# A change to a kernel

A Trainium2 kernel in raw Bass. Each change is traced through the code before it is run; then its result is given, and at the end why.

## The inputs

From the reference program:

~~~python
D_MODEL = 1024
BATCH = 1
SEQ = 256
DEPTH = 2
FOX_HEADS = 4
FOX_HEAD_DIM = 64
MOBA_HEADS = 4
MOBA_HEAD_DIM = 64
MOBA_BLOCK = 256
MOBA_TOPK = 3
MOBA_Q_CHUNK = 32
MLA_HEADS = 8
MLA_NOPE_DIM = 64
MLA_ROPE_DIM = 32
MLA_V_DIM = 64
MLA_Q_RANK = 256
MLA_KV_RANK = 128
ROPE_THETA = 10000.0
T5_BUCKETS = 32
T5_MAX_DISTANCE = 128
Q_BLOCK = 128
D_FF = -(-8 * D_MODEL // (3 * 256)) * 256
RMS_EPS = 1e-6
FOX_W = FOX_HEADS * FOX_HEAD_DIM
MOBA_W = MOBA_HEADS * MOBA_HEAD_DIM
MLA_W = MLA_HEADS * MLA_V_DIM
MIX_WIDTH = FOX_W + MOBA_W + MLA_W
IN_SIZES = (FOX_W, FOX_W, FOX_W, FOX_HEADS, MOBA_W, MOBA_W, MOBA_W, MLA_Q_RANK, MLA_KV_RANK, MLA_ROPE_DIM)
IN_WIDTH = 3 * FOX_W + FOX_HEADS + 3 * MOBA_W + MLA_Q_RANK + MLA_KV_RANK + MLA_ROPE_DIM
DEPTH_2 = 4
CHUNK = 64
N_MIXERS = 3
NORM_EPS = 1e-6
N_SUBLAYER_NORMS = 6
HG_EXPAND = 128
HG_HEADS = D_MODEL // HG_EXPAND
HG_F_DIM = HG_HEADS * HG_EXPAND
HG_V_DIM = D_MODEL // HG_HEADS
HG_BLOCK = 16
HG_MID = HG_BLOCK // 2
def setup_inputs(seed=0):
    out = dict(first_inputs(seed))
    for name, value in second_inputs(seed + 1).items():
        if name != "x":
            out[name + "_2"] = value
    return out
def setup_inputs(seed=0):
    import zlib
    import numpy as np
    out = dict(_drawn_inputs(seed))
    spreads = {}
    factors = {}
    for name, (base, spread) in spreads.items():
        noise = np.random.default_rng([zlib.crc32(name.encode()), seed]).standard_normal(out[name].shape)
        drawn = base * np.exp(spread * noise) if base else spread * noise
        out[name] = __import__('jax').numpy.asarray(drawn.astype(out[name].dtype))
    for name, factor in factors.items():
        out[name] = (out[name] * factor).astype(out[name].dtype)
    return out
~~~

## The kernel

This version passes the check below. Parts that the changes do not touch are left out, as marked.

~~~python
from contextlib import ExitStack, contextmanager
import numpy as np
import concourse.bass as bass
from concourse import mybir
F32 = mybir.dt.float32
F32R = mybir.dt.float32r
U32 = mybir.dt.uint32
ALU = mybir.AluOpType
ACT = mybir.ActivationFunctionType
AXX = mybir.AxisListType.X
P = 128
S = 256
# ... lines 13 to 99 left out
    def step(self, name, sem=None, by=1):
        sem = sem or self.own
        key = sem.name
        self.count[key] = self.count.get(key, 0) + by
        if name:
            self.table[name] = (sem, self.count[key], tuple(i for i, _, _ in self.loops))
        return by
# ... lines 107 to 110 left out
    def at(self, name, back=0):
        if name not in self.table:
            return 1
        sem, value, where = self.table[name]
        mine = {i: reg for i, reg, _ in self.loops}
        for i in where:
            if i not in mine:
                value += (self.trips[i] - 1) * self.per.get((i, sem.name), 0)
        if back:
            value -= back * self.per.get((self.loops[-1][0], sem.name), 0)
        for i in where:
            if i in mine:
                value = mine[i] * self.per.get((i, sem.name), 0) + value
        return value
# ... lines 125 to 134 left out
        before, r, n = dict(self.count), self.r, self.n
# ... lines 136 to 145 left out
def program(nc, A, out, table, per, trips):
    ctx = ExitStack()
    with ctx:
# ... lines 149 to 151 left out
        xn = sb("xn", [P, NT, D])
        tmp = sb("tmp", [P, D])
# ... lines 154 to 158 left out
        h_hi, h_lo = (h_both[:, :, i, :] for i in range(2))
# ... lines 160 to 169 left out
        at = [0]
# ... lines 171 to 190 left out
        vector_step, gpsimd_step = sem("vector_step"), sem("gpsimd_step")
# ... lines 192 to 224 left out
        rot = [xn[:, i // 2, 512 + (i % 2) * 256:768 + (i % 2) * 256] for i in range(4)]
# ... lines 226 to 233 left out
        osb = xn
        at[0] = 0
# ... lines 236 to 239 left out
        osq, hd = (tmp[:, i * 512:i * 512 + 512].rearrange("p (a b) -> p a b", a=2) for i in range(2))
# ... lines 241 to 251 left out
        ho = xn
        at[0] = 0
# ... lines 254 to 261 left out
        o_hi = [a_hi[:, 0:2, :]] + [h_hi[:, 2 * u:2 * u + 2, :] for u in range(1, 4)]
        o_lo = [a_lo[:, 0:2, :]] + [h_lo[:, 2 * u:2 * u + 2, :] for u in range(1, 4)]
# ... lines 264 to 266 left out
        do = xn
        at[0] = 0
        band = m([4, S + P])
        pu = m([4, NT, CH])
        def pooled_parts(g):
            if g == POOL_ORDER[0]:
                return a_hi[:, 0:2, :], a_lo[:, 0:2, :]
            return h_hi[:, 2 * g:2 * g + 2, :], h_lo[:, 2 * g:2 * g + 2, :]
        rows_c, ident_c = tmp[:, 0:P], tmp[:, P:P + 8]
        bucket = tmp[:, 3 * P:3 * P + T5_W]
        rows_v, rows_w = (xn[:, 1, i * P:i * P + P] for i in range(2))
# ... lines 278 to 303 left out
        def part_of(p):
            return 2 if unscaled(p) or modulated(p) else 4
        def modulated(p):
            return p in ("F0", "M1", "F1")
# ... lines 308 to 311 left out
        inverse_row = xn[:, 0, 0:S]
        inverse_diagonal = xn[:, 1, 0:S]
        gate_scaled = xn[:, 0, 2 * S:4 * S]
        low_part = xn[:, 1, 2 * S:4 * S]
# ... lines 316 to 449 left out
        def _(pe):
# ... lines 451 to 465 left out
            def stationary(o, name, ready=None, kt=KD, halfway=None):
                hi, lo = unit()
                for c in range(2):
                    if halfway and c:
                        halfway()
                    for k in range(kt):
# ... lines 472 to 474 left out
                        mm = mm3(o[:, c * S:c * S + S], hi[:, s], lo[:, s], h_hi[:, k, :], h_lo[:, k, :],
                                 k == 0, k == kt - 1)
                mm.then_inc(unit_multiplied, st.step(name, unit_multiplied))
            def stationary_wide(banks, name, halfway=None):
                hi, lo = unit()
                for c in range(2):
                    if halfway and c:
                        halfway()
                    for k in range(KD):
                        s = slice(k * CH + c * P, k * CH + c * P + P)
                        pe.matmul(B[banks[c]], hi[:, s], h_both[:, k, :, :].rearrange("p a b -> p (a b)"), start=k == 0, stop=False)
                        mm = pe.matmul(B[banks[c]][:, 0:S], lo[:, s], h_hi[:, k, :], start=False, stop=k == KD - 1)
# ... lines 487 to 534 left out
            def turned_input(p, t, g):
                pe.wait_ge(vector_step, st.at(f"{input_of[p]}.x{t}.{g}"))
                for k in range(4 * g, 4 * g + 4):
                    mm = pe.transpose(turned_bank(p, t, k), x[:, t, k * P:k * P + P], ident[:, :])
                    if k % 2:
                        mm.then_inc(tensor_step, st.step(f"{p}.tr{t}.{k // 2}"))
# ... lines 541 to 559 left out
            def transposes(p, src, t, name="xn"):
                for k in range(KD):
                    n = part_of(p)
                    if name == "xn" and k % 4 == 0:
                        pe.wait_ge(vector_step, st.at(f"{p}.xn{t}.{k // 4}"))
# ... lines 565 to 567 left out
                    if k % n == n - 1:
                        mm.then_inc(tensor_step, st.step(f"{p}.tr{t}.{k // n}"))
            def first_pair(p, works, turned=False):
                if modulated(p):
                    transposes(p, xn, 0)
# ... lines 573 to 576 left out
                    transposes(p, xn, 1)
# ... lines 578 to 587 left out
                else:
                    units = []
                    if not turned:
                        transposes(p, xn, 0)
                    for i, (work, name) in enumerate(works):
                        units.append(unit())
                        work(units[i], 0, p if i == 0 else None)
                        if i == 0 and not turned:
                            transposes(p, xn, 1)
# ... lines 597 to 599 left out
            def by_tokens(o, n):
                def work(w, t, ready, part=None, ks=range(KD)):
                    hi, lo = w
                    out = o[:, t * n:t * n + n]
                    for k in ks:
# ... lines 605 to 607 left out
                        if part == "rounded":
                            pe.matmul(out, h_hi[:, k, rows_of], hi[:, s], start=k == 0, stop=False)
                            mm = pe.matmul(out, h_lo[:, k, rows_of], hi[:, s], start=False, stop=False)
                        elif part == "rest":
                            mm = pe.matmul(out, h_hi[:, k, rows_of], lo[:, s], start=False, stop=k == KD - 1)
                        else:
                            mm = mm3(out, h_hi[:, k, rows_of], h_lo[:, k, rows_of], hi[:, s], lo[:, s], k == 0, k == KD - 1)
                    return mm
                return work
            def stationary_half(o, w, c, name=None):
                hi, lo = w
                for k in range(KD):
                    s = slice(k * CH + c * P, k * CH + c * P + P)
                    mm = mm3(o[:, c * S:c * S + S], hi[:, s], lo[:, s], h_hi[:, k, :], h_lo[:, k, :], k == 0, k == KD - 1)
                if name:
                    mm.then_inc(unit_multiplied, st.step(name, unit_multiplied))
            def moving_half(o, w, t, name=None):
                hi, lo = w
                for k in range(KD):
                    s = slice(k * CH, k * CH + CH)
                    mm = mm3(o[:, t * CH:t * CH + CH], h_hi[:, k, t * P:t * P + P], h_lo[:, k, t * P:t * P + P],
# ... lines 629 to 631 left out
            def ffn(p, after=lambda c: None):
# ... lines 633 to 664 left out
                for c in range(2):
                    for t in range(NT):
                        mm = pe.transpose(B[6][:, c * S + t * P:c * S + t * P + P],
                                          tmp[:, 2 * S + t * CH + c * P:2 * S + t * CH + c * P + P], ident[:, :])
# ... lines 669 to 688 left out
                into_y_pair(p, (f"{p}.last.down", f"{p}.end.down"), ((a_hi, a_lo), (h_hi, h_lo)), False, True,
                            last_inputs)
            def mixer1(l):
# ... lines 692 to 696 left out
                def at(e):
                    st.r = first + MIX_LOADS[l].index(e)
                first_pair(p, ((by_tokens(B[0], CH), f"{p}.c_q"), (by_tokens(B[1], CH), f"{p}.c_kv")), l == 0)
                at("v_f")
                moving([[(B[2 + t][:, 0:CH + 4], CH + 4)] for t in range(NT)], f"{p}.v_f", CH + 4, h_hi, h_lo, KD, CH + 4)
# ... lines 702 to 794 left out
                def out_unit(w, u, t):
                    return into_y_tile(t, *w, h_hi[:, 2 * u:2 * u + 2, :], h_lo[:, 2 * u:2 * u + 2, :], u == 0, False)
# ... lines 797 to 860 left out
                into_y_pair(p, (f"{p}.out3", f"{p}.out1"), [(h_hi[:, 2 * u:2 * u + 2, :], h_lo[:, 2 * u:2 * u + 2, :]) for u in (3, 1)],
# ... lines 862 to 871 left out
            def hgrn(p):
# ... lines 873 to 876 left out
                def moving_unit(u, e, c, halfway=None):
                    if c:
                        pe.wait_ge(st.sem_of(f"{p}.{e}{c - 1}.ev"), st.at(f"{p}.{e}{c - 1}.ev"))
                    moving([[(B[u][:, t * CH:t * CH + CH], CH)] for t in range(NT)], f"{p}.{e}{c}", CH, h_hi, h_lo, KD, CH, halfway)
                def scores(c):
# ... lines 882 to 889 left out
                    for h in range(2):
                        for t in range(NT):
                            ts = slice(t * P, t * P + P)
                            mm = pe.matmul(B[bi][:, (2 * h + t) * P:(2 * h + t) * P + P], k_r[c % 2][:, h, ts],
                                           q_r[c % 2][:, h, ts], start=True, stop=True)
# ... lines 895 to 912 left out
                def state_product(c):
# ... lines 914 to 916 left out
                    for h in range(2):
                        hh = 2 * c + h
                        mm = pe.matmul(B[bs][:, 2 * P + h * P:2 * P + h * P + P], ksT[:, h, :],
                                       hv[:, 0, hh * P:hh * P + P], start=True, stop=True)
                    mm.then_inc(tensor_step, st.step(f"{p}.s{c}"))
                def outputs(c):
                    bo = 1 if c == 3 else 5
                    pe.wait_ge(vector_step, st.at(f"{p}.atm{c}"))
                    for t in range(NT):
                        if t:
                            pe.wait_ge(vector_step, st.at(f"{p}.S0{c}"))
                        for h in range(2):
                            hh = 2 * c + h
                            o = B[bo][:, (2 * t + h) * P:(2 * t + h) * P + P]
                            mm = pe.matmul(o, atm[:, 2 * h + t, :], hv[:, t, hh * P:hh * P + P], start=True, stop=t == 0)
# ... lines 932 to 934 left out
                def turn(g):
# ... lines 936 to 940 left out
                    for t in range(NT):
# ... lines 942 to 944 left out
                        mm.then_inc(tensor_step, st.step(f"{p}o.tr{t}.{g}"))
                def out_pair(u):
# ... lines 947 to 951 left out
                    into_y_pair(p, (f"{p}.out{u}", f"{p}.out{u + 1}"),
                                [(h_hi[:, 2 * v:2 * v + 2, :], h_lo[:, 2 * v:2 * v + 2, :]) for v in (u, u + 1)],
# ... lines 954 to 1070 left out
            def pooling(p):
# ... lines 1072 to 1080 left out
                tokens = lambda u: moving([[(B[u][:, t * CH:t * CH + CH], CH)] for t in range(NT)], f"{p}.p{u}", CH, h_hi, h_lo, KD, CH)
# ... lines 1082 to 1087 left out
                for g in POOL_ORDER:
# ... lines 1089 to 1096 left out
                    if g != POOL_ORDER[-1]:
                        mm.then_inc(tensor_step, st.step(f"{p}o.tr{g}"))
                g = POOL_ORDER[-1]
                mm.then_inc(unit_multiplied, st.step(f"{p}o.tr{g}", unit_multiplied))
                for n in (0, 2):
                    pair = POOL_ORDER[n:n + 2]
                    into_y_pair(p, [f"{p}.out{v}" for v in pair],
                                [(h_hi[:, 2 * v:2 * v + 2, :], h_lo[:, 2 * v:2 * v + 2, :]) for v in pair], n == 0, n == 2,
# ... lines 1105 to 1120 left out
            sum_columns("M0.direct", early_raw[0], B[3], col[:, C_C + EARLY_DIRECT:C_C + EARLY_DIRECT + 1])
            pe.wait_ge(t5_loaded, st.at("t5.loaded"))
            columns("L0", 43, 2, rows)
            pe.wait_ge(vector_step, st.at("M0.part.1"))
            bias_rows()
            for t in range(NT):
                pe.wait_ge(scalar_step, st.at(f"M0.xn{t}"))
                for k in range(KD):
                    mm = pe.transpose(B[4 + 2 * t + k // 4][:, (k % 4) * P:(k % 4) * P + P], xn[:, t, k * P:k * P + P], ident[:, :])
                    if k % 4 == 3:
                        mm.then_inc(tensor_step, st.step(f"M0.tr{t}.{k // 4}"))
# ... lines 1132 to 1134 left out
            for g in range(2):
                pe.wait_ge(early_summed, len(EARLY_SUMMED) + g)
                sum_columns(f"M0.cols0.{g}", acc, B[2 - g], which=[k + 4 * g for k in (0, 1, 2, 3, 8, 9, 10, 11)])
            pe.wait_ge(vector_step, st.at("M0.ada0.1"))
# ... lines 1139 to 1159 left out
            pe.wait_ge(vector_step, st.at("M1.ada0"))
# ... lines 1161 to 1168 left out
        def _(act):
# ... lines 1170 to 1178 left out
            def square(name, i, src):
                st.apart()
                act.drain()
# ... lines 1182 to 1186 left out
                    hi(lead)
                    to_h(p, 0)
                    act.wait_ge(st.sem_of(f"{post}.y1"), st.at(f"{post}.y1"))
                    square(f"{post}.psq1", 5, Yt[:, 1, :])
                    act.wait_ge(vector_step, st.at(f"{prev}0.1"))
                    square(f"{p}.sq0", 0, x[:, 0, :])
                    hi(lead)
                    to_h(p, 1)
                    act.wait_ge(vector_step, st.at(f"{prev}1.1"))
                    square(f"{p}.sq1", 1, x[:, 1, :])
                    return
                for t in range(NT):
                    if post:
                        act.wait_ge(st.sem_of(f"{post}.y{t}"), st.at(f"{post}.y{t}"))
                        square(f"{post}.psq{t}", 4 + t, Yt[:, t, :])
                    if lead and t == 0:
                        hi(lead)
                    if p and (t == 0 or not post):
                        act.wait_ge(vector_step, st.at(f"{prev}{t}"))
                        square(f"{p}.sq{t}", t, x[:, t, :])
                if p:
                    to_h(p, 0)
                    if post:
                        act.wait_ge(vector_step, st.at(f"{prev}1"))
                        square(f"{p}.sq1", 1, x[:, 1, :])
                    if p[0] == "F":
                        hi(lead)
                    to_h(p, 1)
            def by_token(out, bank):
                for t in range(NT):
                    mm = act.activation(out[:, t, :], bank[:, t * CH:t * CH + CH], ACT.Identity, scale=stat[:, 2, t:t + 1])
                return mm
            def move_inverse(p, out, bank):
                act.wait_ge(tensor_step, st.at(f"{p}.inverse"))
                copy(out, bank[:, 0:S]).then_inc(scalar_step, st.step(f"{p}.inverse.ev"))
            def to_h(p, t, a=None, b=None):
                a, b = gains(p) if a is None else (a, b)
                n = part_of(p)
                for g in range(KD // n):
                    act.wait_ge(tensor_step, st.at(f"{p}.tr{t}.{g}"))
                    if p == "M0":
                        act.wait_ge(vector_step, st.at(f"M0.ada0.{g}"))
# ... lines 1229 to 1234 stand in the diff
                    for c in range(2):
                        mm = copy(low_part[:, c * S:c * S + S], B[banks[c]][:, S:2 * S])
                    mm.then_inc(scalar_step, st.step(f"{p}.{tag}.{which}_low"))
                def body(tag, prev, before=True):
                    if before:
                        hi(2 * D)
                        hi(KD * CH)
                    act.wait_ge(unit_multiplied, st.at(f"{p}.{tag}.gate"))
                    if folded(p) and before:
                        move_low(p, tag, "gate", GATE_BANKS)
                        act.wait_ge(vector_step, st.at(f"{p}.{tag}.scaled"))
                        act.activation(tmp[:, 0:2 * S], gate_scaled, ACT.Silu).then_inc(scalar_step, st.step(f"{p}.{tag}.silu"))
                    elif folded(p):
                        act.wait_ge(gpsimd_step, st.at(f"{p}.rs"))
                        for t in range(NT):
                            mm = act.activation(tmp[:, t * S:t * S + S], B[0][:, t * S:t * S + S], ACT.Silu, scale=stat[:, 2, t:t + 1])
                        mm.then_inc(scalar_step, st.step(f"{p}.{tag}.silu"))
                    else:
                        act.activation(tmp[:, 0:2 * S], B[0], ACT.Silu).then_inc(scalar_step, st.step(f"{p}.{tag}.silu"))
                    hi(KD * CH)
                    if folded(p) and not before:
                        act.wait_ge(tensor_step, st.at(f"{p}.inverse"))
                        copy(inverse_row, B[2][:, 0:S]).then_inc(scalar_step, st.step(f"{p}.inverse.ev"))
                    if wide(p, tag):
                        act.wait_ge(unit_multiplied, st.at(f"{p}.{tag}.up"))
                        move_low(p, tag, "up", UP_BANKS)
                    act.wait_ge(vector_step, st.at(f"{p}.{tag}.mul"))
                    if before:
                        act.wait_ge(unit_multiplied, st.at(f"{p}.{tag}.down"))
                    else:
                        act.wait_ge(tensor_step, st.at(f"{p}.{tag}.turned"))
                    act.activation(a_hi[:, 0:2, :].rearrange("p a b -> p (a b)"), tmp[:, 2 * S:4 * S] if before else B[6], ACT.Copy)\
                        .then_inc(scalar_step, st.step(f"{p}.{tag}.ahi"))
                body("first", None, False)
                body("second", "first")
                after(1)
                if jobs_of(p):
                    prev = "second"
                    for c, tag in enumerate(chunks_of(p), 2):
                        body(tag, prev)
                        after(c)
                        prev = tag
# ... lines 1277 to 1283 left out
                act.activation(tmp[:, 0:2 * S], gate_scaled if folded(p) else B[0], ACT.Silu).then_inc(scalar_step, st.step(f"{p}.last.silu"))
                hi(2 * D)
                act.wait_ge(vector_step, st.at(f"{p}.last.mul"))
                act.activation(h_hi[:, 0:2, :], shape3(tmp[:, 2 * S:4 * S], 2), ACT.Copy)\
# ... lines 1288 to 1297 left out
            def mixer1(l):
# ... lines 1299 to 1329 left out
                i.then_inc(scalar_step, st.step(f"{p}.latT.hh"))
# ... lines 1331 to 1368 left out
                def group_to_h(kind):
# ... lines 1370 to 1372 left out
                    for k in range(a // P, b // P):
                        i = act.activation(h_hi[:, k, :], B[group_banks(kind)[(k - a // P) // 2]][:, (k % 2) * S:(k % 2) * S + S],
# ... lines 1375 to 1410 left out
            def hgrn(p):
# ... lines 1412 to 1460 left out
                def turned(g):
                    for t in range(NT):
                        act.wait_ge(tensor_step, st.at(f"{p}o.tr{t}.{g}"))
                        for k in range(4 * g, 4 * g + 4):
                            i = act.activation(h_hi[:, k, t * P:t * P + P], B[hgrn_bank(t, g)][:, (k % 4) * P:(k % 4) * P + P],
                                               ACT.Identity, scale=col[:, C_GN + int(p[0]) // 3:C_GN + int(p[0]) // 3 + 1])
                        i.then_inc(scalar_step, st.step(f"{p}o.hh{t}.{g}"))
# ... lines 1468 to 1487 left out
            def diff(p):
# ... lines 1489 to 1507 left out
                def squares(u):
# ... lines 1509 to 1512 left out
                    act.activation(tmp[:, 0:2 * S], B[3], ACT.Square).then_inc(scalar_step, st.step(f"{p}.osq{u}"))
# ... lines 1514 to 1548 left out
            def pooling(p):
# ... lines 1550 to 1570 left out
                for g in POOL_ORDER:
                    act.wait_ge(st.sem_of(f"{p}o.tr{g}"), st.at(f"{p}o.tr{g}"))
                    for k in (2 * g, 2 * g + 1):
                        i = act.activation(h_hi[:, k, :], B[g][:, (k % 2) * S:(k % 2) * S + S], ACT.Identity,
                                           scale=col[:, C_PSCALE + k:C_PSCALE + k + 1])
                    i.then_inc(scalar_step, st.step(f"{p}o.hh{g}"))
# ... lines 1577 to 1588 left out
            for t in range(NT):
                square(f"M0.sq{t}", t, x[:, t, :])
            for t in range(NT):
                act.wait_ge(gpsimd_step, st.at(f"M0.rs{t}"))
                act.activation(xn[:, t, :], x[:, t, :], ACT.Identity, scale=stat[:, 2, t:t + 1]).then_inc(scalar_step, st.step(f"M0.xn{t}"))
# ... lines 1594 to 1598 left out
            to_h("M0", 0)
            hi(LEAD)
            to_h("M0", 1)
# ... lines 1602 to 1618 left out
            boundary("M0", "F0", "M0.x", LEAD)
            ffn("F0", LEAD, between_chunks)
            act.wait_ge(vector_step, st.at("M1.ada0"))
# ... lines 1622 to 1636 left out
        def _(dve):
# ... lines 1638 to 1640 left out
            def lo_part(a, b):
                s = st.n % RING
                return dve.tensor_tensor(w_lo[s][:, a:b], raw[st.r % RING][:, a:b], w_hi[s][:, a:b].bitcast(F32), ALU.subtract)
# ... lines 1644 to 1650 left out
            def lo(n):
                dve.wait_ge(unit_rounded, st.units(st.n + 1, 1))
                s = st.n % RING
                dve.tensor_tensor(w_lo[s][:, 0:n], raw[st.r % RING][:, 0:n], w_hi[s][:, 0:n].bitcast(F32),
                                          ALU.subtract).then_inc(unit_split, st.step("", unit_split))
                st.r += 1
                st.n += 1
            def ts(o, i, a, b, op0=ALU.mult, op1=ALU.add):
                return dve.tensor_scalar(o, i, a, b, op0, op1) if b is not None else \
                    dve.tensor_scalar(o, i, a, None, op0)
# ... lines 1661 to 1664 left out
            def pre(p, t):
                dve.wait_ge(gpsimd_step, st.at(f"{p}.rs{t}"))
                for g in range(2):
                    ts(xn[:, t, g * 512:g * 512 + 512], x[:, t, g * 512:g * 512 + 512], stat[:, 2, t:t + 1], None)\
                        .then_inc(vector_step, st.step(f"{p}.xn{t}.{g}"))
            def boundary(done, p, n=0, factor=1.0, lead=0):
                def post_norm(t):
# ... lines 1672 to 1675 left out
                    dve.scalar_tensor_tensor(tmp[:, :], Yt[:, t, :], stat[:, 2, 4 + t:5 + t], post[n][:, :],
                                             ALU.mult, ALU.mult)
                    dve.drain()
                    dve.scalar_tensor_tensor(x[:, t, :], tmp[:, :], factor, x[:, t, :], ALU.mult, ALU.add)\
                        .then_inc(vector_step, st.step(f"{done}.x{t}"))
                def post_norm_halves(t):
                    dve.wait_ge(gpsimd_step, st.at(f"{done}.prs{t}"))
                    dve.wait_ge(st.sem_of(f"{done}.post"), st.at(f"{done}.post"))
                    if t:
                        dve.wait_ge(vector_step, st.at(f"{done}.x0"))
                    for g in range(2):
                        s = slice(g * 512, g * 512 + 512)
                        dve.scalar_tensor_tensor(tmp[:, s], Yt[:, t, s], stat[:, 2, 4 + t:5 + t], post[n][:, s],
                                                 ALU.mult, ALU.mult)
                        dve.drain()
                        dve.scalar_tensor_tensor(x[:, t, s], tmp[:, s], factor, x[:, t, s], ALU.mult, ALU.add)\
                            .then_inc(vector_step, st.step(f"{done}.x{t}.{g}"))
                    st.alias(f"{done}.x{t}", f"{done}.x{t}.1")
                if unscaled(p):
                    post_norm_halves(0)
                    to_h(p, 0)
                    lo_first(p, lead)
                    post_norm_halves(1)
                    to_h(p, 1)
                    lo_second(lead)
                    return
                post_norm(0)
                if modulated(p):
                    lo_first(p, lead)
                    pre(p, 0)
                    post_norm(1)
                    to_h(p, 0)
                    lo_second(lead)
                    pre(p, 1)
                    to_h(p, 1)
                    return
                if p:
                    pre(p, 0)
                post_norm(1)
                if p:
                    dve.wait_ge(vector_step, st.at(f"{done}.x1"))
                    to_h(p, 0)
                    pre(p, 1)
                    lo(lead)
                    to_h(p, 1)
            def to_h(p, t, a=None, b=None):
                a, b = gains(p) if a is None else (a, b)
                for g in range(KD // part_of(p)):
                    to_h_part(p, t, g, a, b)
# ... lines 1725 to 1743 stand in the diff
                    i.then_inc(vector_step, st.step(f"{p}.h{t}.{g}"))
            def ffn(p, lead, after=lambda c: None):
                def jobs(place):
                    for n, (what, i) in enumerate(jobs_of(p).get(place, ()), job_number(p, place, 0) or 0):
                        dve.wait_ge(job_loaded[n % RING], 16 * (n // RING + 1))
                        if n:
                            dve.wait_ge(job_summed, n)
                        v = job_raw[n % RING]
                        if what == "gate":
                            o = acc[:, D:2 * D]
                            dve.scalar_tensor_tensor(o, v[:, 0:D], col[:, C_C + 2 * i:C_C + 2 * i + 1], o, ALU.mult, ALU.add)\
                                .then_inc(vector_step, st.step(f"{p}.even{i}"))
                            dve.wait_ge(vector_step, st.at(f"{p}.even{i}"))
                            dve.scalar_tensor_tensor(o, v[:, D:2 * D], col[:, C_C + 2 * i + 1:C_C + 2 * i + 2], o, ALU.mult, ALU.add)\
                                .then_inc(job_summed, st.step(f"{p}.acc2", job_summed))
                        else:
                            o = acc if what else acc_next
                            if i == 0:
                                dve.wait_ge(bias_loaded, st.at(f"M1.bias{what}"))
                            dve.scalar_tensor_tensor(o, v, col[:, C_C + i:C_C + i + 1], o, ALU.mult, ALU.add)\
                                .then_inc(job_summed, st.step(f"M1.acc{what}", job_summed))
                def join(tag, which, banks):
                    dve.wait_ge(scalar_step, st.at(f"{p}.{tag}.{which}_low"))
                    for c in range(2):
                        s = slice(c * S, c * S + S)
                        i = tt(gate_scaled[:, s], B[banks[c]][:, 0:S], low_part[:, s], ALU.add)
                    i.then_inc(vector_step, st.step(f"{p}.{tag}.{which}_joined"))
                    dve.wait_ge(vector_step, st.at(f"{p}.{tag}.{which}_joined"))
                def scaled(tag):
                    if folded(p):
                        dve.wait_ge(unit_multiplied, st.at(f"{p}.{tag}.gate"))
                        if tag == "second":
                            dve.wait_ge(scalar_step, st.at(f"{p}.inverse.ev"))
                        if wide(p, tag):
                            join(tag, "gate", GATE_BANKS)
                        tt(shape3(gate_scaled, 2), shape3(gate_scaled if wide(p, tag) else B[0], 2),
                           inverse_row.unsqueeze(1).to_broadcast([P, 2, S]), ALU.mult)\
                            .then_inc(vector_step, st.step(f"{p}.{tag}.scaled"))
                def body(tag, prev, before=True, c=0):
                    if before:
                        lo(2 * D)
                        scaled(tag)
# ... lines 1786 to 1793 left out
                    tt(tmp[:, 2 * S:4 * S], tmp[:, 0:2 * S], gate_scaled if wide(p, tag) else B[1], ALU.mult)\
# ... lines 1795 to 1800 left out
                    tt(flat(a_lo[:, 0:2, :]), tmp[:, 2 * S:4 * S] if before else B[6], flat(a_hi[:, 0:2, :].bitcast(F32)), ALU.subtract)\
# ... lines 1802 to 1821 left out
                tt(tmp[:, 2 * S:4 * S], tmp[:, 0:2 * S], B[1], ALU.mult)\
                    .then_inc(vector_step, st.step(f"{p}.last.mul"))
                dve.wait_ge(scalar_step, st.at(f"{p}.last.ahi"))
                tt(h_lo[:, 0:2, :], shape3(tmp[:, 2 * S:4 * S], 2), h_hi[:, 0:2, :].bitcast(F32), ALU.subtract)\
# ... lines 1826 to 1855 left out
            def first_mac(k):
# ... lines 1857 to 1859 left out
                i = dve.scalar_tensor_tensor(acc, v, c, acc, ALU.mult, ALU.add) if k else ts(acc, v, c, None)
                i.then_inc(unit_split, st.step("M0.ring", unit_split))
                st.r += 1
            def early_mac(i):
# ... lines 1864 to 1867 left out
                else:
                    dve.wait_ge(unit_split, st.at("M0.ring"))
# ... lines 1870 to 1876 left out
            def direct_part():
                dve.wait_ge(scalar_step, st.at("L0.col"))
                dve.wait_ge(tensor_step, st.at("M0.direct"))
                tt(col[:, C_PART:C_PART + KD], B[3][:, 0:KD], col[:, C_BIAS:C_BIAS + KD], ALU.add).then_inc(vector_step, st.step("M0.part.0"))
                dve.scalar_tensor_tensor(col[:, C_PART + KD:C_PART + 2 * KD], B[3][:, KD:2 * KD], 1.0,
                                         col[:, C_BIAS + KD:C_BIAS + 2 * KD], ALU.add, ALU.add).then_inc(vector_step, st.step("M0.part.1"))
            def first_half_modulation(g):
                dve.wait_ge(vector_step, st.at("M0.part.1"))
                dve.wait_ge(tensor_step, st.at(f"M0.cols0.{g}"))
# ... lines 1886 to 1888 left out
                dve.drain()
                tt(col[:, s(C_MIXA)], col[:, s(C_PART + KD)], col[:, s(C_MIX)], ALU.mult).then_inc(vector_step, st.step(f"M0.ada0.{g}"))
            def first_modulation(l):
                dve.wait_ge(scalar_step, st.at(f"L{l}.col"))
                dve.wait_ge(tensor_step, st.at(f"M{l}.cols0"))
                ts(col[:, C_MIXB:C_MIXB + KD], B[3][:, 0:KD], 1.0, None)
                dve.scalar_tensor_tensor(col[:, C_MIXA:C_MIXA + KD], B[3][:, KD:2 * KD], 1.0, col[:, C_MIX:C_MIX + KD],
                                         ALU.add, ALU.mult).then_inc(vector_step, st.step(f"M{l}.ada0"))
# ... lines 1897 to 1902 left out
            def mixer1(l):
                p = f"M{l}"
                first = st.r - 2
                def at(e):
                    st.r = first + MIX_LOADS[l].index(e)
# ... lines 1908 to 1917 left out
                heads = lambda dst, b, name: (
                    ts(dst[0:HD, 0:4:2, :], shape3(b[0:HD, :], 2), 1.0, None),
                    ts(dst[HD:P, 1:4:2, :], shape3(b[HD:P, :], 2), 1.0, None).then_inc(vector_step, st.step(name)))
# ... lines 1921 to 1924 left out
                for t in range(NT):
                    ts(lat[:, t, 0:CH], lat[:, t, 0:CH], stat[:, 2, 2 * t:2 * t + 1], None)
                    ts(lat[:, t, CH:CH + P], lat[:, t, CH:CH + P], stat[:, 2, 2 * t + 1:2 * t + 2], None).then_inc(vector_step, st.step(f"{p}.latn{t}"))
                mac_of(1)
                lo_of("uq")
                dve.wait_ge(scalar_step, st.at(f"{p}.latT.hh"))
                for k in range(3):
                    i = dve.scalar_tensor_tensor(a_lo[:, k, :], B[4 + k // 2][:, (k % 2) * S:(k % 2) * S + S],
                                                 col[:, C_QLAT + k:C_QLAT + k + 1], a_hi[:, k, :].bitcast(F32),
                                                 ALU.mult, ALU.subtract)
# ... lines 1935 to 1939 left out
                ts(qlat[:, 1, :, :].rearrange("p h d -> p (h d)")[:, 0:512], B[3], 1.0, None).then_inc(vector_step, st.step(f"{p}.uq.ev1"))
                lo_of("k_f")
                for c in range(2):
                    dve.wait_ge(unit_multiplied, st.at(f"{p}.ukv{c}"))
                    for t in range(NT):
                        v = B[[(0, 4), (5, 1)][c][t]].rearrange("p (h d) -> p h d", h=4)
                        ts(klat[:, t, 4 * c:4 * c + 4, 0:HD], v[:, :, 0:HD], 1.0, None)
                        ts(vc[:, t, c * CH:c * CH + CH].rearrange("p (h d) -> p h d", h=4), v[:, :, HD:P], 1.0, None).then_inc(vector_step, st.step(f"{p}.ukv{c}.ev"))
# ... lines 1948 to 1965 left out
                def move_keys(g):
                    dve.wait_ge(tensor_step, st.at(f"{p}.ctk{g}"))
                    ts(kcT[0:MLA_QK, 2 * g:2 * g + 2, :], shape3(B[7][0:MLA_QK, :], 2), 1.0, None).then_inc(vector_step, st.step(f"{p}.ck{g}"))
# ... lines 1969 to 1977 left out
                def normed(kind):
                    n, a, b = GROUPS[kind]
                    dve.wait_ge(gpsimd_step, st.at(f"{p}.ors.{kind}"))
                    for t in range(NT):
                        ts(osb[:, t, a:b], osb[:, t, a:b], stat[:, 2, 3 * t + n:3 * t + n + 1], None).then_inc(vector_step, st.step(f"{p}.on.{kind}"))
                def group_to_h(kind):
                    n, a, b = GROUPS[kind]
                    dve.wait_ge(scalar_step, st.at(f"{p}.ohh.{kind}"))
                    for k in range(a // P, b // P):
                        i = dve.scalar_tensor_tensor(h_lo[:, k, :], B[group_banks(kind)[(k - a // P) // 2]][:, (k % 2) * S:(k % 2) * S + S],
                                                     col[:, C_GROUP + k:C_GROUP + k + 1], h_hi[:, k, :].bitcast(F32), ALU.mult, ALU.subtract)
                    i.then_inc(vector_step, st.step(f"{p}.oh.{kind}"))
                for s in range(19):
# ... lines 1991 to 2024 left out
                    elif s == 12:
                        dve.wait_ge(tensor_step, st.at(f"{p}.cols1"))
                        ts(col[:, C_FFNB:C_FFNB + KD], B[4][:, 0:KD], 1.0, None).then_inc(vector_step, st.step(f"{p}.ada1"))
# ... lines 2028 to 2049 left out
            def hgrn(p):
# ... lines 2051 to 2054 left out
                def forget(c):
# ... lines 2056 to 2062 left out
                    for h in range(2):
                        k = 2 * c + h + 8 * layer
                        ts(hf[:, h, :], hf[:, h, :], col[:, C_OML + k:C_OML + k + 1], col[:, C_LBV + k:C_LBV + k + 1]).then_inc(vector_step, st.step(f"{p}.f{c}.{h}"))
                    dve.wait_ge(vector_step, st.at(f"{p}.f{c}.1"))
                    ts(flat(hk), flat(hf), -1.0, 1.0).then_inc(vector_step, st.step(f"{p}.k{c}"))
                    follow()
                def sums_of(c):
# ... lines 2070 to 2076 left out
                    ts(ends[:, :, 1:NHB + 1], flat(hb)[:, HB - 1:2 * S:HB].rearrange("p (a b) -> p a b", a=4), 1.0, None)\
                        .then_inc(vector_step, st.step(f"{p}.ends{c}"))
                    tt(blocks(hd), blocks(hb), blocks(hb)[:, :, HB // 2:HB // 2 + 1].to_broadcast(full), ALU.subtract)
# ... lines 2080 to 2085 left out
                    tt(gaps.rearrange("p a (i j) -> p a i j", i=NHB), after.unsqueeze(3).to_broadcast(grid),
                       after.unsqueeze(2).to_broadcast(grid), ALU.subtract).then_inc(vector_step, st.step(f"{p}.gaps{c}"))
                    tt(blocks(hl), blocks(hb)[:, :, HB - 1:HB].to_broadcast(full), blocks(hb), ALU.subtract)
                    dve.wait_ge(vector_step, st.at(f"{p}.gaps{c}"))
                    ts(flat(gaps), flat(gaps), 0.0, None, ALU.min).then_inc(vector_step, st.step(f"{p}.dl{c}"))
# ... lines 2091 to 2122 left out
                def state(c):
# ... lines 2124 to 2126 left out
                    ts(flat(S0), B[3 if c == 3 else 7][:, 2 * P:4 * P], 1.0, None).then_inc(vector_step, st.step(f"{p}.S0{c}"))
                def heads_of(c):
                    return ho[:, :, c * CH:c * CH + CH].rearrange("p t (h d) -> p t h d", h=2)
                def gated(c):
# ... lines 2131 to 2135 left out
                    ts(hstat[:, 4:8], hstat[:, 0:4], 1.0 / P, EPS).then_inc(vector_step, st.step(f"{p}.oms{c}"))
# ... lines 2137 to 2147 left out
                def turned(g):
                    gn = col[:, C_GN + layer:C_GN + layer + 1]
                    for t in range(NT):
                        dve.wait_ge(scalar_step, st.at(f"{p}o.hh{t}.{g}"))
                        for k in range(4 * g, 4 * g + 4):
                            i = dve.scalar_tensor_tensor(h_lo[:, k, t * P:t * P + P], B[hgrn_bank(t, g)][:, (k % 4) * P:(k % 4) * P + P],
                                                         gn, h_hi[:, k, t * P:t * P + P].bitcast(F32), ALU.mult, ALU.subtract)
# ... lines 2155 to 2183 left out
            def diff(p):
                dve.wait_ge(vectors_loaded, st.at(f"{p}.const"))
                for h in range(DIFF_H):
                    ts(dbias[:, h, :], cdist, -(2.0 ** (-8.0 * (h + 1) / DIFF_H)), None)
# ... lines 2188 to 2208 left out
                tt(lam2[:, 4:5], lam2[:, 3:4], lam2[:, 2:3], ALU.subtract)
                ts(col[:, C_SUBS:C_SUBS + 1], col[:, C_SUBLN:C_SUBLN + 1], 1.0 - lam_init, None)
                dve.drain()
                ts(lam2[:, 5:6], lam2[:, 4:5], -lam_init, None, ALU.add)
# ... lines 2213 to 2223 left out
                def combine(j):
# ... lines 2225 to 2230 left out
                    dve.drain()
                    ts(dt1[:, j % 2, 0:w], dp[:, (i + 1) % 4, 0:w], dstat[:, 2, i + 1:i + 2], lam2[:, 5:6],
                       ALU.mult, ALU.mult)
                    dve.drain()
                    dve.scalar_tensor_tensor(dw[:, j % 2, 0:w], dp[:, i % 4, 0:w], dstat[:, 2, i:i + 1],
                                                     dt1[:, j % 2, 0:w], ALU.mult, ALU.add).then_inc(vector_step, st.step(f"{p}.w{j}"))
                def sums(u):
                    dve.wait_ge(scalar_step, st.at(f"{p}.osq{u}"))
                    dve.tensor_reduce(dstat[:, 3, 8 * u:8 * u + 4], tmp[:, 0:2 * S].rearrange("p (a b) -> p a b", a=4), AXX, ALU.add)\
# ... lines 2240 to 2245 left out
                def to_out(u):
                    dve.wait_ge(scalar_step, st.at(f"{p}.ohh{u}"))
                    dve.scalar_tensor_tensor(o_lo[u], shape3(B[(7, 7, 0, 1)[u]], 2), col[:, C_SUBS:C_SUBS + 1],
                                             o_hi[u].bitcast(F32), ALU.mult, ALU.subtract).then_inc(vector_step, st.step(f"{p}.oh{u}"))
# ... lines 2250 to 2276 left out
            def pooling(p):
                def to_group(g):
                    dve.wait_ge(scalar_step, st.at(f"{p}.pth{g}"))
                    hi, low = pooled_parts(g)
                    tt(low, shape3(B[g], 2), hi.bitcast(F32), ALU.subtract)\
                        .then_inc(vector_step, st.step(f"{p}.pt{g}"))
                def to_out(g):
                    dve.wait_ge(scalar_step, st.at(f"{p}o.hh{g}"))
                    for k in (2 * g, 2 * g + 1):
                        i = dve.scalar_tensor_tensor(h_lo[:, k, :], B[g][:, (k % 2) * S:(k % 2) * S + S],
                                                     col[:, C_PSCALE + k:C_PSCALE + k + 1],
                                                     h_hi[:, k, :].bitcast(F32), ALU.mult, ALU.subtract)
# ... lines 2289 to 2305 left out
            mx, sm = xn[:, 0, 0:8], xn[:, 0, 8:16]
            def lower_bounds_in():
                dve.wait_ge(scalar_step, st.at("W.col"))
                tt(mx, lb(0), lb(1), ALU.max)
                for i in (2, 3):
                    dve.drain()
                    tt(mx, mx, lb(i), ALU.max)
                dve.drain()
                for i in range(4):
                    tt(lb(i), lb(i), mx, ALU.subtract).then_inc(vector_step, st.step("lb.in"))
            def lower_bounds():
                dve.wait_ge(scalar_step, st.at("lb.exp"))
                tt(sm, lb(0), lb(1), ALU.add)
                for i in (2, 3):
                    dve.drain()
                    tt(sm, sm, lb(i), ALU.add)
                dve.drain()
                dve.reciprocal(mx, sm)
                dve.drain()
                for i in range(4):
                    tt(lb(i), lb(i), mx, ALU.mult)
                dve.drain()
                tt(sm, lb(0), lb(1), ALU.add)
                dve.drain()
                tt(sm, sm, lb(2), ALU.add)
                dve.drain()
                tt(sm, sm, lb(3), ALU.add)
                dve.drain()
                v = lambda i: col[:, C_LBV + 8 * i:C_LBV + 8 * i + 8]
                tt(v(0), lb(0), lb(0), ALU.subtract)
                tt(v(1), sm, lb(0), ALU.subtract)
                dve.drain()
                ts(col[:, C_OML:C_OML + 16], col[:, C_LBV:C_LBV + 16], -1.0, 1.0)
# ... lines 2339 to 2345 left out
            lo_first("M0", LEAD)
            to_h_part("M0", 0, 0)
            first_half_modulation(1)
            lo_second(LEAD)
            to_h_part("M0", 0, 1)
            lo(LEAD)
            to_h("M0", 1)
# ... lines 2353 to 2356 left out
                    lower_bounds()
                    gate_gain("F0", post[1], "F0.rows2", "F0.gain")
                elif c == 9:
                    first_modulation(1)
            def gate_of_last(c):
                if c == 7:
                    gate_gain("F1", post[1], "F1.rows2", "F1.gain")
            mixer1(0)
            boundary("M0", "F0", 0, 1.0, LEAD)
            ffn("F0", LEAD, between_chunks)
            boundary("F0", "M1", 1, 1.0, LEAD)
            mixer1(1)
            boundary("M1", "F1", 0, 1.0, LEAD)
            ffn("F1", LEAD, gate_of_last)
            boundary("F1", names[0], 1, 1.0, LEAD)
            for s, p in enumerate(names):
                more = s + 1 < len(names)
                if p[1] == "m":
                    (hgrn, diff, pooling)[int(p[0]) % 3](p)
                else:
                    ffn(p, LEAD if more else 0)
                boundary(p, names[s + 1] if more else None, s % 2, 1.0 if p[1] == "m" else 0.5, LEAD if more else 0)
        @block.gpsimd
        def _(pool):
            st = steps(pool, gpsimd_step)
            def rms(name, after, i0, i1, n, i2=1):
                pool.wait_ge(scalar_step, st.at(after))
                st.apart()
                a = slice(i0, i1, i2)
                pool.tensor_scalar(stat[:, 1, a], stat[:, 0, a], 1.0 / n, EPS, ALU.mult, ALU.add).then_inc(gpsimd_step, st.step(f"{name}.ms"))
                pool.wait_ge(gpsimd_step, st.at(f"{name}.ms"))
                st.apart()
                pool.tensor_tensor(stat[:, 2, a], stat[:, 1, a], half_power[:, 0:(i1 - i0 + i2 - 1) // i2],
                                           ALU.pow).then_inc(gpsimd_step, st.step(name))
            def folded_rms(post, t):
                pool.wait_ge(scalar_step, st.at(f"{post}.psq{t}"))
                i = 4 + t
                pool.tensor_scalar(stat[:, 1, i:i + 1], stat[:, 0, i:i + 1], 1.0 / D, stat[:, 3, t:t + 1], ALU.mult, ALU.add)\
                    .then_inc(gpsimd_step, st.step(f"{post}.prs{t}.ms"))
                pool.wait_ge(gpsimd_step, st.at(f"{post}.prs{t}.ms"))
                pool.tensor_tensor(stat[:, 2, i:i + 1], stat[:, 1, i:i + 1], half_power[:, 0:1], ALU.pow)\
                    .then_inc(gpsimd_step, st.step(f"{post}.prs{t}"))
# ... lines 2399 to 2408 stand in the diff
                    if folded(post):
                        folded_rms(post, t)
                    elif post:
                        rms(f"{post}.prs{t}", f"{post}.psq{t}", 4 + t, 5 + t, D)
                    if p and not unscaled(p) and not (modulated(p) and t):
                        rms(f"{p}.rs{t}", f"{p}.sq{t}", t, t + 1, D)
                if modulated(p):
                    unshifted(p, 0)
                    rms(f"{p}.rs1", f"{p}.sq1", 1, 2, D)
                    unshifted(p, 1)
                if unscaled(p):
                    rms(f"{p}.rs", f"{p}.sq1", 0, 2, D)
                    pool.wait_ge(gpsimd_step, st.at(f"{p}.rs"))
                    for t in range(NT):
                        d = pool.tensor_scalar(inverse_diagonal[:, t * P:t * P + P], ident[:, :], stat[:, 2, t:t + 1], 0.0, ALU.mult, ALU.add)
                    d.then_inc(gpsimd_step, st.step(f"{p}.diagonal"))
                    pool.tensor_scalar(stat[:, 3, 0:2], stat[:, 1, 0:2], EPS, 0.0, ALU.mult, ALU.add).then_inc(gpsimd_step, st.step(f"{p}.eps"))
                    pool.wait_ge(gpsimd_step, st.at(f"{p}.eps"))
            def acc_bias(third, l, o):
                pool.memset(o, 0.0).then_inc(gpsimd_step, st.step(f"M{l}.zero{third}"))
                pool.wait_ge(gpsimd_step, st.at(f"M{l}.zero{third}"))
                pool.dma_start(o[0:1, :], A["b_ada"][l:l + 1, third * ADA_W:third * ADA_W + ADA_W])\
                    .then_inc(bias_loaded, st.step(f"M{l}.bias{third}", bias_loaded, 16))
            def vec(t, l):
                return t[l:l + 1, :].rearrange("a (k p) -> (a k) p", p=P)
            def group_norm(p, kind):
                n, a, b = GROUPS[kind]
                both = slice(n, n + 4, 3)
                pool.wait_ge(scalar_step, st.at(f"{p}.osq.{kind}1"))
                st.apart()
                pool.tensor_scalar(stat[:, 1, both], stat[:, 0, both], 1.0 / (b - a), EPS, ALU.mult, ALU.add)\
                    .then_inc(gpsimd_step, st.step(f"{p}.oms.{kind}"))
                pool.wait_ge(gpsimd_step, st.at(f"{p}.oms.{kind}"))
                st.apart()
                pool.tensor_tensor(stat[:, 2, both], stat[:, 1, both], half_power[:, 0:2], ALU.pow)\
                    .then_inc(gpsimd_step, st.step(f"{p}.ors.{kind}"))
            def mixer1(l):
                p = f"M{l}"
                if l == 0:
                    pool.wait_ge(tensor_step, st.at("M0.cols0.1"))
                    acc_bias(1, 0, acc)
# ... lines 2450 to 2470 left out
                for h in range(2):
                    c = SUM_ROWS[h]
                    pool.tensor_tensor(logf[:, :, c:c + 33:32], ft[:, 0, :, h:4:2], ft[:, 1, :, h:4:2], ALU.subtract)\
# ... lines 2474 to 2479 left out
                for tag, v, heads in (("q", qlat, MLA_H), ("k", None, 1)):
# ... lines 2481 to 2495 left out
                    pool.tensor_tensor(o1, r[0], r[1], ALU.subtract)
# ... lines 2497 to 2590 left out
            boundary(None, "M0")
# ... lines 2592 to 2604 left out
            gain_row("M0", 0, 0)
# ... lines 2606 to 2608 left out
            boundary("M0", "F0")
            pool.wait_ge(vector_step, st.at("M0.x1"))
# ... lines 2611 to 2670 left out
~~~

## The check

Each version is built for the chip and then run in the instruction-level simulator with its race detector on. The run must end, and the outputs must be finite and agree with the reference within bounds. A version can fail by a data race, a semaphore race, a deadlock, NaN or inf, wrong values, a read of memory that it has not written, or a refusal by the build. The simulator fills memory that was never written with NaN and refuses most reads of bytes that still belong to an earlier tile.

## Change 1, to the kernel above

~~~diff
--- before.py
+++ after.py
@@ -1229,6 +1229,8 @@
                     for k in range(n * g, n * g + n):
                         i = act.activation(h_hi[:, k, t * P:t * P + P], turned_bank(p, t, k), ACT.Identity,
                                            scale=a(k), bias=b(k) if b else 0.0)
+                        if modulated(p) and k == 2 * g:
+                            i.then_inc(scalar_step, st.step(f"{p}.he{t}.{g}"))
                     i.then_inc(scalar_step, st.step(f"{p}.hh{t}.{g}"))
             def ffn(p, lead, after=lambda c: None):
                 def move_low(p, tag, which, banks):
@@ -1725,19 +1727,30 @@
             def to_h_part(p, t, g, a=None, b=None):
                     a, b = gains(p) if a is None else (a, b)
                     n = part_of(p)
-                    dve.wait_ge(scalar_step, st.at(f"{p}.hh{t}.{g}"))
                     part = lambda k: turned_bank(p, t, k)
                     if modulated(p):
+                        k = 2 * g + 1
+                        dve.wait_ge(tensor_step, st.at(f"{p}.tr{t}.{g}"))
+                        if p == "M0":
+                            dve.wait_ge(vector_step, st.at(f"M0.ada0.{g}"))
+                        ts(tmp[:, k * P:k * P + P], part(k), a(k), b(k))
+                        dve.wait_ge(scalar_step, st.at(f"{p}.hh{t}.{g}"))
+                        dve.drain()
+                        dve.tensor_tensor(h_lo[:, k, t * P:t * P + P], tmp[:, k * P:k * P + P],
+                                          h_hi[:, k, t * P:t * P + P].bitcast(F32), ALU.subtract)
                         dve.wait_ge(gpsimd_step, st.at(f"{p}.unshifted{t}.{g}"))
-                    elif b:
+                        k = 2 * g
+                        dve.scalar_tensor_tensor(h_lo[:, k, t * P:t * P + P], part(k), a(k), xn[:, t, k * P:k * P + P], ALU.mult, ALU.subtract)\
+                            .then_inc(vector_step, st.step(f"{p}.h{t}.{g}"))
+                        return
+                    dve.wait_ge(scalar_step, st.at(f"{p}.hh{t}.{g}"))
+                    if b:
                         for k in range(n * g, n * g + n):
                             ts(tmp[:, k * P:k * P + P], part(k), a(k), b(k))
                         dve.drain()
                     for k in range(n * g, n * g + n):
                         o, h = h_lo[:, k, t * P:t * P + P], h_hi[:, k, t * P:t * P + P].bitcast(F32)
-                        if modulated(p):
-                            i = dve.scalar_tensor_tensor(o, part(k), a(k), xn[:, t, k * P:k * P + P], ALU.mult, ALU.subtract)
-                        elif b:
+                        if b:
                             i = dve.tensor_tensor(o, tmp[:, k * P:k * P + P], h, ALU.subtract)
                         else:
                             i = dve.scalar_tensor_tensor(o, part(k), a(k), h, ALU.mult, ALU.subtract)
@@ -2399,10 +2412,10 @@
             def unshifted(p, t):
                 _, b = gains(p)
                 for g in range(4):
-                    pool.wait_ge(scalar_step, st.at(f"{p}.hh{t}.{g}"))
-                    for k in (2 * g, 2 * g + 1):
-                        i = pool.tensor_scalar(xn[:, t, k * P:k * P + P], h_hi[:, k, t * P:t * P + P].bitcast(F32), b(k), 0.0,
-                                               ALU.subtract, ALU.add)
+                    pool.wait_ge(scalar_step, st.at(f"{p}.he{t}.{g}"))
+                    k = 2 * g
+                    i = pool.tensor_scalar(xn[:, t, k * P:k * P + P], h_hi[:, k, t * P:t * P + P].bitcast(F32), b(k), 0.0,
+                                           ALU.subtract, ALU.add)
                     i.then_inc(gpsimd_step, st.step(f"{p}.unshifted{t}.{g}"))
             def boundary(post, p):
                 for t in range(NT):
~~~

### Trace

1. Diff, hunk by hunk.
 - ACT `to_h`: for `modulated(p)`, the first activation of each pair (`k == 2 * g`) also increments `scalar_step` under the new name `{p}.he{t}.{g}`.
 - DVE `to_h_part`: the modulated path now computes the odd `k` itself. It waits for `tr{t}.{g}`, writes `tmp[:, k*P:k*P+P]` from the PSUM tile `part(k)`, waits for `hh`, drains, and subtracts `h_hi`. The even `k` keeps the `xn` route after `unshifted`. The unmodulated path loses only its modulated branches.
 - Pool `unshifted`: waits for `he` instead of `hh` and rewrites only `xn` of the even `k`.

2. Which p and which trips? `modulated` is `p in ("F0", "M1", "F1")`, and `part_of` gives 2 there, so `KD // 2` = 4 groups. g=0 holds k=0,1; g=1 holds k=2,3; g=3 holds k=6,7. In ACT, `k == 2 * g` hits the first of the two on every trip. The second activation carries `hh`. Each group therefore makes two increments, `he` then `hh`, in ACT program order, both counted through `st.step`. The name `he` is registered by the same code that increments it. The nested `if p == "M0"` in DVE can never be true, because M0 is not modulated.

3. Is the Pool's earlier start safe? It reads `h_hi[:, 2g, ...]`, whose writer is exactly the activation carrying `he`. It overwrites `xn[:, t, 2g*P:...]`, which PE read for its transpose; ACT waited on `tr{t}.{g}` before that activation, so the transpose of the pair is complete. Only the even slice is written, and DVE reads only that slice after `unshifted{t}.{g}`. The reduced coverage matches its reader.

4. Do both results have the right value? Odd k: `part*a + b - h_hi`, through `tmp`. Even k: `part*a - (h_hi - b)`. Both are the low part of `part*a + b`. For the odd k, `dve.drain()` stands between the write of `tmp` and its read, and `hh` covers `h_hi`. The final `h{t}.{g}` increment sits on the even instruction, with the odd one issued earlier on the same queue. Between them stands the `unshifted` wait, which says nothing about the odd instruction's completion. The VectorE page of the Trainium skill describes a pipeline that empties before the next op starts, and the removed code likewise put one increment on the last of two. No wrong value follows from this.

5. Are `a(k)` and `b(k)` ready when DVE reads them without `hh`? For M1, `ada0` is written by DVE itself in `first_modulation(1)`, called in `between_chunks` at c == 9, before `boundary("F0", "M1", ...)`. For F0 the printed `C_FFNB` write is in mixer1 at s == 12. The post-norm `dve.drain()` calls of the boundary lie in between. No stale scalar is apparent; the definition of `gains` is left out.

6. Who else is reading the PSUM tile at that time? Removed from the front of the modulated path: `dve.wait_ge(scalar_step, st.at(f"{p}.hh{t}.{g}"))`. It made DVE read `part` only after ACT had finished both tiles of the pair. Now the first DVE read is
 `ts(tmp[:, k * P:k * P + P], part(k), a(k), b(k))`
 behind only `dve.wait_ge(tensor_step, st.at(f"{p}.tr{t}.{g}"))`. ACT waits for the same `tr{t}.{g}`, then runs `act.activation(h_hi[:, k, ...], turned_bank(p, t, k), ...)` for k=2g and k=2g+1. `part` is that same `turned_bank(p, t, k)`.
 At g=0, t=0: `tr0.0` releases both engines. ACT reads k=0, then k=1; DVE reads k=1. Nothing orders DVE's read of k=1 against ACT's read of k=1, and these are the very same bytes, hence the same bank and all four quadrants. A separate bank for each k would not separate them.
 g=2 (k=4,5) and g=3, t=1 (k=6,7) repeat this.

7. Does read against read matter? The PSUM page of the Trainium skill states that two engines reading one bank and quadrant together raise a collision, ScalarE read with VectorE read included, and that colliding reads mostly return wrong data. The hardware does not arbitrate. Could another wait close it? DVE reaches g=0 of t=0 after `post_norm(1)`, so ACT may often be ahead by then, but no semaphore says so. At g=1, DVE has waited for `hh0.0` and `unshifted0.0`, which cover only the preceding pair. At t=1, `pre(p, 1)` is followed by `to_h(p, 1)`, and PE's `tr1.0` releases both engines together. The overlap is then the likely case. The question stays open against the code: a PSUM bank conflict.

8. A second place: `tmp`. In the modulated boundary, `post_norm(1)` ends with `scalar_tensor_tensor(x[:, t, :], tmp[:, :], ...)`, reading all 1024 columns, and `to_h(p, 0)` follows. Its first instruction now writes `tmp[:, 128:256]`. Is that write ordered behind the read?
 - `tr0.0` depends on `xn0.0`, produced by `pre(p, 0)` before `post_norm(1)`, so it orders nothing here.
 - The new `dve.drain()` comes after the write.
 - The plain branch has `dve.wait_ge(vector_step, st.at(f"{done}.x1"))` before its `to_h`, and `post_norm_halves` waits for `x0` before it rewrites `tmp`. The modulated branch has neither at this point.
 The Trainium skill does not say that a write after a read on DVE needs a semaphore; its measured hazard is read after write. This remains a possible second race, weaker than step 7.

9. Does reuse of `tmp` between t=0 and t=1 hold? The slice for k=1, read at t=0 g=0, is followed by the drains of g=1, 2 and 3 before it is rewritten at t=1. The slice for k=7, read at t=0 g=3, is followed by the t=1 drains of g=0 to 2. Both are ordered. Later ACT writes of `tmp` in the FFN wait for `gate`, which needs the finished h. The code of M1 is partly left out, so other users of `tmp` inside it stay open.

10. Could there be a deadlock from the new order? DVE waits on `tr`, then `hh`, then `unshifted`. ACT needs only `tr` on the printed lines, and Pool needs `he`. None of the three waits for the current `h{t}.{g}` inside the group. No cycle appears, and the operands are legal: Pool touches SBUF only, and DVE has one PSUM input.

11. Weighing. The arithmetic, names and counts are in order. What was lost with the removed `hh` wait is the separation of ACT and DVE on one PSUM bank; both are now released by the same transpose increment and read the same tile. That is ranked first, with the unguarded rewrite of `tmp` after `post_norm(1)` behind it. Both belong to the same class. The remaining doubt is whether the check counts two reads of a bank as a conflict, and whether ACT happens to stay ahead. The forecast is a race report, most likely the PSUM bank conflict at the first modulated boundary.

Verdict before the run: it fails with a data race (chance of passing: 27 in 100).

### Result

The version failed with a data race.

~~~text
PsumBankConflict: PSUM bank conflict (core 0): DVE READ(B2) and the earlier Activation READ(B2) both use PSUM bank 2, partitions 0-31, and nothing orders them: the earlier instruction is Activation instruction #152 and engine DVE is only synchronized with Activation instructions through #150.
Prior Instruction I-13442 : ACT Activation out=[dt.float32r@h_both_set+512:[[4096, 128], [1, 128]]] in=[dt.float32@B2_set+128:[[512, 128], [1, 128]], dt.float32@col_set+65:[[278, 128], [1, 1]], dt.float32@col_set+57:[[278, 128], [1, 1]], 0] func=ActivationFunctionType.Identity  update:S[scalar_step]++1
Current Instruction I-16261 : DVE TensorScalarPtr wait:S[tensor_step]>=76 out=[dt.float32@tmp_set+128:[[1024, 128], [1, 128]]] in=[dt.float32@B2_set+128:[[512, 128], [1, 128]], dt.float32@col_set+57:[[278, 128], [1, 1]], dt.float32@col_set+65:[[278, 128], [1, 1]]] op0=AluOpType.mult reverse0=False op1=AluOpType.add reverse1=False apply_transpose=False is_tensor_scalar_addr=False is_scalar_tensor_tensor=False is_tensor_tensor_scan=False negate_second_output=False 
~~~

## Trying a fix

Step 6 found it: `tr{t}.{g}` (`tensor_step` 76) releases DVE's `ts` on B2 before Activation #152, the `hh` activation. DVE is synchronized only through #150. The `hh` wait must precede that read. Step 8's unguarded `tmp` rewrite gets the plain branch's `x1` wait.

~~~diff
--- before.py
+++ after.py
@@ -1707,4 +1707,5 @@
                     pre(p, 0)
                     post_norm(1)
+                    dve.wait_ge(vector_step, st.at(f"{done}.x1"))
                     to_h(p, 0)
                     lo_second(lead)
@@ -1731,9 +1732,8 @@
                     if modulated(p):
                         k = 2 * g + 1
-                        dve.wait_ge(tensor_step, st.at(f"{p}.tr{t}.{g}"))
+                        dve.wait_ge(scalar_step, st.at(f"{p}.hh{t}.{g}"))
                         if p == "M0":
                             dve.wait_ge(vector_step, st.at(f"M0.ada0.{g}"))
                         ts(tmp[:, k * P:k * P + P], part(k), a(k), b(k))
-                        dve.wait_ge(scalar_step, st.at(f"{p}.hh{t}.{g}"))
                         dve.drain()
                         dve.tensor_tensor(h_lo[:, k, t * P:t * P + P], tmp[:, k * P:k * P + P],
~~~

`hh` now comes after both ACT reads of the pair and before either DVE read, as in the passing kernel, and it implies the transposes. The `x1` wait counts an increment DVE has already issued, so it closes no cycle, and no count changes. Pool still rewrites only the even slice. The risk left is a left-out user of `tmp` or a left-out bank mapping; the passing version's order makes both unlikely. Chance of passing: 88 in 100.

The patched version passed the check.

The patched version passed, though it was not run on a chip. The `hh` move cures the reported fault: both reads of a pair now have an order. It gives up the overlap of DVE's odd-tile `ts` with ACT's reads. The Pool's earlier start and the odd subtraction before `unshifted` stay. The `x1` wait was not tested alone, so its need is not proven.

## Why change 1 failed

The check reports accesses by two engines to one PSUM bank and quadrant that nothing orders, reads against reads included. Before the change the `hh` wait stood in front of every `part(k)` read. By the PSUM page that step 7 names, a chip is harmed when the reads overlap: an error is raised and colliding readers mostly get wrong data. How often they would overlap was not run.

The trace in hindsight. The forecast was right, and step 6 decided it. The doubt left in step 11, whether the check counts two reads of a bank, is settled: it does. Whether ACT "happens to stay ahead" does not matter to the checker, which asks for an order.

Step 8's possible second race, the write of `tmp[:, 128:256]` after `post_norm(1)`, was not reported. The patched version puts the `x1` wait in front of it, so the runs do not show whether the check would have accepted it without one.

Step 5 rested on the left-out `gains`, and step 9 left other M1 users of `tmp` open. The patched version still writes the odd tiles to `tmp`, and its pass shows no fault there.

To carry over. When a change moves one engine's access to PSUM ahead of its wait for another engine's access to the same bank and quadrant, check that some other wait still orders the two, even where both only read. A shared wait on the producing transposes does not.
